# A change to a kernel

A Trainium2 kernel in Tile. Each change is traced through the code before it is run; then its result is given, and at the end why.

## The inputs

From the reference program:

~~~python
D_MODEL = 1024
BATCH = 1
SEQ = 2048
DEPTH = 1
PLE_DIM = 256
D_MIX = D_MODEL
M_HEADS = 4
M_HEAD_DIM = D_MIX // 2 // M_HEADS
M_WIDTH = M_HEADS * M_HEAD_DIM
CHUNK = 64
CONV_WIDTH = 4
F_BIAS_LO = 3.0
F_BIAS_HI = 6.0
A_HEADS = 4
A_HEAD_DIM = (D_MIX - M_WIDTH) // A_HEADS
A_QK_DIM = A_HEAD_DIM // 2
A_WIDTH = A_HEADS * A_HEAD_DIM
ROPE_THETA = 500000.0
ROPE_DIM = A_QK_DIM // 4
Q_BLOCK = 128
D_FF = 4 * D_MODEL
EPS = 1e-6
SPLIT_SIZES = (M_WIDTH, M_WIDTH, M_WIDTH, M_WIDTH, M_HEADS, M_HEADS, A_WIDTH, A_WIDTH, A_WIDTH)
D_IN = 4 * M_WIDTH + 2 * M_HEADS + 3 * A_WIDTH
kernel_name = 'hybrid_mlstm_diffattn_block'
_first_inputs = setup_inputs
_narrow_inputs = setup_inputs
~~~

The reference program's inputs, by name, type and shape:

~~~text
x: float32 [1, 2048, 1024]
p: float32 [1, 1, 2048, 256]
attn_norm_g: float32 [1, 1024]
w_in: float32 [1, 1024, 3592]
conv_w: float32 [1, 4, 1024]
conv_b: float32 [1, 1024]
igate_b: float32 [1, 4]
fgate_b: float32 [1, 4]
mlstm_norm_g: float32 [1, 512]
q_norm_g: float32 [1, 64]
k_norm_g: float32 [1, 64]
lambda_q1: float32 [1, 64]
lambda_k1: float32 [1, 64]
lambda_q2: float32 [1, 64]
lambda_k2: float32 [1, 64]
attn_sub_norm_g: float32 [1, 512]
w_out: float32 [1, 1024, 1024]
mlp_norm_g: float32 [1, 1024]
w_up: float32 [1, 1024, 4096]
w_down: float32 [1, 4096, 1024]
ple_norm_g: float32 [1, 1024]
w_ple_gate: float32 [1, 1024, 1024]
w_ple_proj: float32 [1, 256, 1024]
~~~

## The kernel

This version passes the check below. Parts that the changes do not touch are left out, as marked.

~~~python
from contextlib import ExitStack
import concourse.bass as bass
import concourse.tile as tile
from concourse import mybir
from concourse._compat import with_exitstack
F32 = mybir.dt.float32
F32R = mybir.dt.float32r
BF16 = mybir.dt.bfloat16
AF = mybir.ActivationFunctionType
ALU = mybir.AluOpType
AX = mybir.AxisListType
PSUM = bass.MemoryType.PSUM
DRAM = bass.MemoryType.DRAM
P = 128
D = 1024
S = 2048
KT = D // P
NH = 4
FF = 4096
EPS = 1e-6
T1 = 512
NT1 = S // T1
T2 = 1024
NT2 = S // T2
LAM_INIT = 0.8 - 0.6
QSC = 128.0 ** -0.5
NW, NR, NKT, LEAD = 8, 2, 4, 4
PACE = 0.85
KSD = 1
NKS = 2
FY = 1.2
AHEAD = 1
MOVES = [(("z", "s"), ("z", "ta")), (), (("ta", "s"),), (("z", "s"),)]
ORDER = [("a", 0), ("a", 1), ("a", 2), ("m", 0), ("m", 1), ("a", 3), ("m", 2), ("m", 3)]
@with_exitstack
def hybrid_block(ctx: ExitStack, tc: tile.TileContext, a: dict, out: bass.AP):
    nc = tc.nc
    const = ctx.enter_context(tc.tile_pool(name="const", bufs=1))
    dram = ctx.enter_context(tc.tile_pool(name="dram", bufs=1, space=DRAM))
    shared = ctx.enter_context(tc.tile_pool(name="shared", bufs=1))
    banks = Banks(ctx.enter_context(tc.tile_pool(name="banks", bufs=1, space=PSUM)))
    yT = [dram.tile([D, T2], F32, name=f"yT_d{i}") for i in range(NT2)]
    hd = dram.tile([D, T1], F32, name="h_d")
    qkdr = dram.tile([NH, NT1, P, 4, T1], F32, name="qk_d")
    vdr = dram.tile([NH // 2, NT1, P, 4, 2 * P], F32, name="v_d")
    wbuf = shared.tile([P, 2 * NW * 528], F32R, name="wbuf")
    ubuf = shared.tile([P, 16 * T1], F32R, name="ubuf")
    ybuf = shared.tile([P, 3 * 1024], F32R, name="ybuf")
    pre = shared.tile([P, T1], F32, name="pre")
    acc0 = shared.tile([P, T1], F32, name="acc0")
    rbuf = shared.tile([P, max(4096, 3072 + NR * 528)], F32, name="rbuf")
    ident = const.tile([P, P], F32, name="ident")
    identr = const.tile([P, P], F32R, name="identr")
    identb = const.tile([P, P], BF16, name="identb")
    masks = const.tile([P, 2, P], BF16, name="masksb")
    ones = const.tile([P, P], F32, name="ones")
    nc.vector.memset(ones, 1.0)
    negh = const.tile([P, 1], F32, name="negh")
    g23 = const.tile([P, 3, KT], F32, name="g23")
    nc.vector.memset(negh, -0.5)
    warm = const.tile([P, 1], F32, name="warm")
    nc.scalar.activation(warm, negh, AF.Copy)
    def split(raw, hi, lo, eng=nc.gpsimd):
        nc.scalar.activation(hi, raw, AF.Copy)
        eng.tensor_tensor(out=lo, in0=raw, in1=hi.bitcast(F32), op=ALU.subtract)
    nb = T1 // P
    def rstd_col(sq, pc, v):
        for b in range(nb):
            nc.tensor.matmul(pc[:, b:b + 1], lhsT=sq[:, b * P:(b + 1) * P], rhs=ones[:, 0:1], start=True, stop=True)
        nc.vector.tensor_scalar(out=v, in0=pc[:, 0:nb], scalar1=1.0 / D, scalar2=EPS, op0=ALU.mult, op1=ALU.add)
        nc.gpsimd.tensor_tensor(out=v, in0=v, in1=negh.broadcast_to([P, nb]), op=ALU.pow)
    def spread(v, pb, out_t):
        for b in range(nb):
            nc.vector.tensor_scalar(out=out_t[:, b * P:(b + 1) * P], in0=ident, scalar1=v[:, b:b + 1], scalar2=None,
                                    op0=ALU.mult)
        nc.tensor.matmul(pb, lhsT=ones, rhs=out_t, start=True, stop=True)
        nc.vector.tensor_copy(out_t, pb)
    phase1(tc, a, wbuf, ubuf, rbuf, banks, yT, hd, qkdr, vdr, ident, identr, identb, masks, ones, negh, split, rstd_col, spread, acc0)
    phase2(tc, a, wbuf, ubuf, rbuf, ybuf, pre, acc0, g23, banks, yT, hd, out, split, rstd_col, spread)
def cut(buf, base, *dims, cast=None):
    n = 1
    for d in dims:
        n *= d
    t = buf[:, base:base + n]
    if cast:
        t = t.bitcast(cast)
    if len(dims) == 2:
        t = t.rearrange("p (a b) -> p a b", a=dims[0])
    elif len(dims) == 3:
        t = t.rearrange("p (a b c) -> p a b c", a=dims[0], b=dims[1])
    return t
class Ring:
    def __init__(self, pool):
        self.pool = pool
        self.sets = {}
    def put(self, tag, tiles):
        self.sets[tag] = [tiles, 0]
    def tile(self, shape, dtype, tag=None, name=None, bufs=1):
        tag = tag or name
        if tag not in self.sets:
            b = self.pool.tile([shape[0], bufs] + list(shape[1:]), dtype, name=f"{tag}_r")
            self.put(tag, [b[:, i] for i in range(bufs)])
        e = self.sets[tag]
        t = e[0][e[1] % len(e[0])]
        e[1] += 1
        return t
def mm3(nc, ps, pairs, start=True, stop=True):
    n = len(pairs)
    for i, (lh, ll, rh, rl) in enumerate(pairs):
        nc.tensor.matmul(ps, lhsT=lh, rhs=rh, start=(start and i == 0), stop=False)
        nc.tensor.matmul(ps, lhsT=lh, rhs=rl, start=False, stop=False)
        nc.tensor.matmul(ps, lhsT=ll, rhs=rh, start=False, stop=(stop and i == n - 1))
class Banks:
    def __init__(self, pool):
        self.b = [pool.tile([P, T1], F32, name=f"bank{i}") for i in range(8)]
    def deal(self, **n):
        self.rings, self.at = {}, {}
        i = 0
        for k, c in n.items():
            self.rings[k] = self.b[i:i + c]
            self.at[k] = 0
            i += c
        assert i <= 8
    def move(self, src, dst):
        r = self.rings[src]
        k = self.at[src] % len(r)
        b = r[k]
        self.rings[src] = r[k + 1:] + r[:k]
        self.at[src] = 0
        d = self.rings[dst]
        k = self.at[dst] % len(d)
        self.rings[dst] = d[k:] + [b] + d[:k]
        self.at[dst] = 0
    def tile(self, shape, dtype, tag):
        r = self.rings[tag]
        t = r[self.at[tag] % len(r)]
        self.at[tag] += 1
        return cut(t[0:shape[0]], 0, *shape[1:], cast=None if dtype == F32 else dtype)
def phase1(tc, a, wbuf, ubuf, rbuf, ps, yT, hd, qkdr, vdr, ident, identr, identb, masks, ones, negh, split, rstd_col, spread, acc0):
    nc = tc.nc
    with ExitStack() as ctx:
        pool = lambda name, bufs=1, **k: ctx.enter_context(tc.tile_pool(name=name, bufs=bufs, **k))
        pa = Ring(pool("p1a"))
        pu = Ring(pool("p1u"))
        st = Ring(pool("p1s"))
        pm = Ring(pool("p1m"))
        pc = pool("p1c")
        pw = Ring(None)
        half = NW * 528
        for tag, base in (("whi", 0), ("wlo", half)):
            pw.put(tag, [cut(wbuf, base + i * 528, 2, 264) for i in range(NW)])
        pu.put("xk", [cut(rbuf, i * 1024, KT, P) for i in range(2)])
        pu.put("sq", [cut(rbuf, 2048, KT, P)])
        pw.put("wraw", [cut(rbuf, 3072 + i * 528, 2, 264) for i in range(NR)])
        gcol = pc.tile([P, KT], F32, name="gcol")
        nc.sync.dma_start(gcol, a["attn_g"])
        cw = pc.tile([P, 8, 4], F32, name="cw")
        cb = pc.tile([P, 8], F32, name="cb")
        gb = pc.tile([P, 8], F32, name="gb")
        small = pc.tile([P, 16], F32, name="small")
        mg, sg, le, nlam, mrow = small[:, 0:4], small[:, 4:8], small[:, 8:10], small[:, 10:11], small[0:1, 11:15]
        qkg = pc.tile([P, 2, 64], F32, name="qkg")
        rope = pc.tile([P, 16, 2, 16], F32, name="rope")
        def constants():
            nc.sync.dma_start(ident, a["ident"])
            nc.vector.tensor_copy(identr, ident)
            nc.vector.tensor_copy(identb, ident)
            nc.vector.tensor_tensor(out=sel, in0=ident[:, 0:16], in1=ident[:, 32:48], op=ALU.add)
            nc.sync.dma_start(cw, a["conv_w"])
            nc.sync.dma_start(cb, a["conv_b"])
# ... lines 171 to 180 left out
            mtmp = pa.tile([P, 2 * P], F32, tag="vs", name="vs", bufs=2).rearrange("p (a b) -> p a b", a=2)
            nc.sync.dma_start(mtmp, a["masks"])
            nc.vector.tensor_copy(masks, mtmp)
            lv = pa.tile([P, 2 * P], F32, tag="vs", name="vs", bufs=2).rearrange("p (a b) -> p a b", a=4)
            nc.sync.dma_start(lv, a["lam"].broadcast_to([P, 4, 64]))
            nc.vector.tensor_tensor(out=lv[:, 0:4:2], in0=lv[:, 0:4:2], in1=lv[:, 1:4:2], op=ALU.mult)
            nc.vector.tensor_reduce(out=le, in_=lv[:, 0:4:2], op=ALU.add, axis=AX.X)
            nc.scalar.activation(le, le, AF.Exp)
            nc.vector.tensor_tensor(out=nlam, in0=le[:, 1:2], in1=le[:, 0:1], op=ALU.subtract)
            nc.vector.tensor_scalar(out=nlam, in0=nlam, scalar1=LAM_INIT, scalar2=None, op0=ALU.subtract)
        sel = pc.tile([P, 16], F32R, name="sel")
        tail = pc.tile([P, 8, 3], F32, name="tail")
        nc.vector.memset(tail, 0.0)
        nc.vector.memset(mrow, 0.0)
        C1 = [pc.tile([P, 129], F32, name=f"C1_{h}") for h in range(NH)]
        w_in = a["w_in"]
        Uh = cut(ubuf, 0, 4, KT, P)
        Ul = cut(ubuf, 4096, 4, KT, P)
        gB = gcol.unsqueeze(2).broadcast_to([P, KT, P])
        pl = lambda t: t.rearrange("p a b -> p (a b)")
        def load_w(g, width, first=False):
            r = []
            for k in range(0, KT, 2):
                raw = pw.tile([P, 2, 264], F32, tag="wraw")[:, :, :width]
                hi = pw.tile([P, 2, 264], F32R, tag="whi")
                lo = pw.tile([P, 2, 264], F32R, tag="wlo")
                nc.sync.dma_start(raw, w_in[g, :, k:k + 2, :width])
                hi, lo = hi[:, :, :width], lo[:, :, :width]
                if first and k % 4 == 0:
                    nc.vector.tensor_copy(hi, raw)
                    nc.vector.tensor_tensor(out=lo, in0=raw, in1=hi.bitcast(F32), op=ALU.subtract)
                else:
                    split(raw, hi, lo)
                r += [(hi[:, i], lo[:, i]) for i in range(2)]
            return r
        wseq, wq = [], []
        for kind, j in ORDER:
            if kind == "a":
                wseq += [(8, 264)] + [(8 + g, 256) for g in range(1, 6)]
            else:
                wseq += [(g, 256) for g in (0, 1, 2, 3, 4, 5, 7, 6)]
        def next_w():
            while wseq and len(wq) < 1 + AHEAD:
                wq.append(load_w(*wseq.pop(0)))
            return wq.pop(0)
        def u_front(j, tb):
            if rcol[j] is None:
                rcol[j] = pc.tile([P, 2, 4], F32, name=f"rcol{j}")
                stats.add(j)
            xk = pu.tile([P, KT, P], F32, tag="xk", name="xk")
            start = j == 0 and tb == 0 and j in stats
            if start:
                for k in range(KT):
                    if k % 4 == 0:
                        nc.sync.dma_start(xk[:, k:k + 4], a["x_in"][0, :, k:k + 4])
                    if k == 0:
                        wq.append(load_w(*wseq.pop(0), True))
                    nc.scalar.activation(Uh[:, 0, k], xk[:, k], AF.Copy, scale=gcol[:, k:k + 1])
                    nc.vector.scalar_tensor_tensor(out=Ul[:, 0, k], in0=xk[:, k], scalar=gcol[:, k:k + 1],
                                                   in1=Uh[:, 0, k].bitcast(F32), op0=ALU.mult, op1=ALU.subtract)
            else:
                nc.sync.dma_start(xk, a["x_in"][4 * j + tb])
            acc = None
            if j in stats:
                sq = pu.tile([P, KT, P], F32, tag="sq", name="sq", bufs=1)
                acc = pu.tile([P, P], F32, tag="acc", name="acc", bufs=2)
                nc.scalar.activation(pl(sq), pl(xk), AF.Square)
                n = KT // 2
                while n:
                    o = sq[:, 0:n] if n > 1 else acc.unsqueeze(1)
                    (nc.gpsimd if j > 0 else nc.vector).tensor_tensor(out=o, in0=sq[:, 0:n], in1=sq[:, n:2 * n], op=ALU.add)
                    n //= 2
            if not start:
                nc.vector.tensor_tensor(out=xk, in0=xk, in1=gB, op=ALU.mult)
            return None if start else xk, acc
        def u_back(j, tb, xk, acc):
            if xk is not None:
                split(xk, Uh[:, tb], Ul[:, tb], nc.gpsimd if j and tb % 2 else nc.vector)
            if acc is not None:
                r = rcol[j]
                c = r[:, 0, tb:tb + 1]
                pr = ps.tile([P, 1], F32, "m")
                nc.tensor.matmul(pr, lhsT=acc, rhs=ones[:, 0:1], start=True, stop=True)
                nc.vector.tensor_scalar(out=c, in0=pr, scalar1=1.0 / D, scalar2=EPS, op0=ALU.mult, op1=ALU.add)
                nc.gpsimd.tensor_tensor(out=c, in0=c, in1=negh, op=ALU.pow)
                nc.vector.tensor_scalar(out=r[:, 1, tb:tb + 1], in0=c, scalar1=0.5, scalar2=None, op0=ALU.mult)
        def make_u(j, fronts):
            for tb in range(4):
                u_back(j, tb, *(fronts.pop(0) if fronts else u_front(j, tb)))
            stats.discard(j)
        stats = set()
        rcol = [None] * NT1
        todo = []
        def step_m(n=1):
            while n and todo:
                try:
                    next(todo[0])
                    n -= 1
                except StopIteration:
                    todo.pop(0)
        def flush_m():
            while todo:
                step_m()
        def nat(W, tb, n, z):
            prs = [(Uh[:, tb, k], Ul[:, tb, k], W[k][0][:, :n], W[k][1][:, :n]) for k in range(KT)]
            for q in range(2):
                mm3(nc, z[:, :n], prs[4 * q:4 * q + 4], q == 0, q == 1)
                step_m(1)
                yield 1.4
        def trn(W, m, z):
            b = slice(m * P, (m + 1) * P)
            prs = [(W[k][0][:, b], W[k][1][:, b], Uh[:, :, k], Ul[:, :, k]) for k in range(KT)]
            for q in range(4):
                mm3(nc, z.rearrange("p (a b) -> p a b", a=4), prs[2 * q:2 * q + 2], q == 0, q == 3)
                step_m(1)
                yield 1.4
        cols = [[] for _ in range(NT1)]
        def z_attn(j, ahead):
            late = []
            for g in range(6):
                n = 264 if g == 0 else 256
                if g == 5:
                    ahead()
                W = next_w()
                if g == 0:
                    G = pm.tile([P, 2, NH, 4], F32, tag="G", name="G", bufs=1)
                for tb in range(4):
                    z = ps.tile([P, T1], F32, "z")
# ... lines 309 to 314 left out
                    if g % 3 == 0:
                        vs = pa.tile([P, 2 * P], F32, tag="vs", name="vs", bufs=2)
                        nc.scalar.activation(vs, z[:, 0:256], AF.Copy, scale=r)
                        nc.sync.dma_start(vdr[g // 3, j, :, tb], vs)
                    else:
                        h = 2 * (g // 3) + g % 3 - 1
                        KS = qk_prep(nc, pa, st, 4 * j + tb, z, r, qkg, rope, negh, j < KSD)
                        late.append((KS, qkdr[h, j, :, :, tb * P:(tb + 1) * P]))
                    if len(late) >= NKS or (late and g % 3 == 0):
                        k_out(nc, pa, ps, identr, *late.pop(0), j < KSD)
                if g == 0:
                    todo.append(gates(tc, nc, pm, ps, G, mrow, ident, ones, cols[j]))
            for x in late:
                k_out(nc, pa, ps, identr, *x, j < KSD)
        def z_mlstm(j, ahead):
            rrow = pu.tile([P, T1], F32, tag="row", name="row", bufs=1)
            spread(rcol[j][:, 0], ps.tile([P, T1], F32, "m"), rrow)
            for h in range(NH):
                V1 = pm.tile([P, 4, 129], F32, tag="V1", name="V1", bufs=2)
                og = pm.tile([P, 4, P], F32, tag="og", name="og", bufs=2)
                qk = []
                def vo():
                    W = next_w()
                    for tb in range(4):
                        z = ps.tile([P, T1], F32, "z")
                        yield from nat(W, tb, 256, z)
                        nc.scalar.activation(V1[:, tb, 0:128], z[:, 0:128], AF.Copy, scale=rcol[j][:, 0, tb:tb + 1])
                        nc.scalar.activation(og[:, tb], z[:, 128:256], AF.Tanh, scale=rcol[j][:, 1, tb:tb + 1])
                    nc.vector.memset(V1[:, :, 128:129], 1.0)
                def qkt():
                    W = next_w()
                    for m in range(2):
                        z = ps.tile([P, T1], F32, "z")
                        yield from trn(W, m, z)
                        blk = 4 * m + h
                        zc = pm.tile([P, 3 + T1], F32, tag="zc", name="zc", bufs=2)
# ... lines 351 to 353 left out
                        cv = pm.tile([P, T1], F32, tag="cv", name="cv", bufs=1)
# ... lines 355 to 360 left out
                        th = pm.tile([P, T1], F32, tag="qT" if m == 0 else "kT", name="qkT", bufs=1)
                        nc.scalar.activation(th, cv, AF.Tanh)
                        nc.vector.scalar_tensor_tensor(out=th, in0=th, scalar=1.0, in1=cv, op0=ALU.add, op1=ALU.mult)
                        qk.append(th)
                for part in ((vo, qkt) if h < NH - 1 else (qkt, vo)):
                    if h == NH - 1 and part is vo:
                        ahead()
                    yield from part()
                todo.append(mlstm(tc, nc, pm, ps, st, j, h, qk[0], qk[1], V1, og, cols[j], C1[h], mg[:, h:h + 1], sel,
                                  ident, identb, masks, negh, yT))
        units = [(j, h, tb) for j in range(NT1) for h in range(NH) for tb in range(4)]
        done = set()
        def attention():
            KK, VV, YO, Q, F, B = {}, {}, {}, {}, {}, {}
            n = len(units)
            def load_q(u):
                j, h, tb = units[u]
                qt = pa.tile([P, 2, 2, 2 * P], F32R, tag="QT", name="QT", bufs=2)
                for e in range(2):
                    for d in range(2):
                        nc.sync.dma_start(qt[d * 64:(d + 1) * 64, e].bitcast(F32),
                                          qkdr[h, j, e * 64:(e + 1) * 64, 0:2, tb * P:(tb + 2) * P])
                Q[u] = Q[u + 1] = qt
            for u in range(n + 2):
                fg, bg = iter(()), iter(())
                v = u
                if v < n:
                    j, h, tb = units[v]
                    while j not in done:
                        yield 0.0
                    if v % 2 == 0:
# ... lines 392 to 398 left out
                    if tb == 0:
                        KK[h] = []
                        for jj in range(j + 1):
                            kt = pa.tile([P, 2, T1], F32R, tag="KT", name="kt", bufs=NKT)
                            nc.sync.dma_start(kt.bitcast(F32), qkdr[h, jj, :, 2:4])
                            KK[h].append(kt)
                    F[v] = []
                    fg = attn_front(nc, pa, ps, st, 4 * j + tb, Q.pop(v)[:, :, :, (tb % 2) * P:(tb % 2 + 1) * P], KK[h],
                                    nlam, identb, masks, F[v])
                v = u - 1
                if 0 <= v < n:
                    j, h, tb = units[v]
                    if tb == 0:
                        VV[h] = []
                        for jj in range(j + 1):
                            vt = pa.tile([P, 4, P], F32, tag="V", name="vt", bufs=4)
                            nc.sync.dma_start(vt, vdr[h // 2, jj, :, :, (h % 2) * P:(h % 2 + 1) * P])
                            VV[h].append(vt)
                    B[v] = []
                    bg = attn_back(nc, pa, ps, st, 4 * j + tb, h, F.pop(v), VV[h], ident, negh, B[v])
                live = [fg, bg]
                first = True
                for _ in range(LEAD):
                    for x in fg:
                        yield x
                        break
                while live:
# ... lines 426 to 430 left out
                    if first:
                        first = False
                        v = u - 2
                        if 0 <= v < n:
                            j, h, tb = units[v]
                            if tb == 0:
                                YO[h] = pa.tile([P, T1], F32, tag="yo", name="yo", bufs=1)
                            py = ps.tile([P, P], F32, "ta")
                            nc.tensor.transpose(py, B.pop(v)[0], ident)
                            nc.scalar.activation(YO[h][:, tb * P:(tb + 1) * P], py, AF.Copy, scale=sg[:, h:h + 1])
                            if tb == 3:
                                nc.sync.dma_start(yT[j // 2][(4 + h) * P:(5 + h) * P, (j % 2) * T1:(j % 2 + 1) * T1], YO[h])
        def first_out():
# ... lines 444 to 448 left out
            def load(m):
                raw = pw.tile([P, KT, P], F32, tag="oraw")
                hi = pw.tile([P, KT, P], F32R, tag="ohi")
                lo = pw.tile([P, KT, P], F32R, tag="olo")
                nc.sync.dma_start(raw, a["w_out"][m])
                split(raw, hi, lo)
                return hi, lo
            Y = []
            for k in range(KT):
                raw = pu.tile([P, T1], F32, tag="yraw")
# ... lines 459 to 464 left out
            W = [load(0), load(1)]
            for m in range(KT):
                hi, lo = W.pop(0)
                hm = pu.tile([P, T1], F32, tag="hm")
                nc.sync.dma_start(hm, a["xT"][m * P:(m + 1) * P, 0:T1])
                z = ps.tile([P, T1], F32, "z")
# ... lines 471 to 475 left out
                sq = pu.tile([P, T1], F32, tag="yraw") if m else acc0
# ... lines 477 to 482 left out
        def project():
            fronts = []
            for i, (kind, j) in enumerate(ORDER):
                if i == 0 or j != ORDER[i - 1][1]:
                    make_u(j, fronts)
                def ahead():
                    if i + 1 < len(ORDER) and ORDER[i + 1][1] != j:
                        fronts.extend(u_front(ORDER[i + 1][1], tb) for tb in range(2))
                yield from (z_mlstm if kind == "m" else z_attn)(j, ahead)
                if kind == "a":
                    done.add(j)
            yield from first_out()
        ps.deal(s=1, ta=1, z=4, m=2)
# ... lines 496 to 498 left out
        while 0 not in done:
# ... lines 500 to 525 left out
def gates(tc, nc, pm, ps, G, mrow, ident, ones, cols):
    g = lambda shape, nm: pm.tile(shape, F32, tag="g_" + nm, name="g_" + nm, bufs=1)
# ... lines 528 to 536 left out
    pt = ps.tile([P, 2, P], F32, "m")
# ... lines 538 to 546 left out
    p2 = ps.tile([1, 2, NH, 4], F32, "m")
    nc.tensor.matmul(p2[:, 0], lhsT=ml[:, 127:128], rhs=ident[0:16, 0:16], start=True, stop=True)
    nc.tensor.matmul(p2[:, 1], lhsT=b[:, 127:128], rhs=ident[0:16, 0:16], start=True, stop=True)
    mb = g([1, 2, NH, 4], "mb")
    nc.vector.tensor_copy(mb, p2)
# ... lines 552 to 560 left out
    p3 = ps.tile([16, 2], F32, "m")
    nc.tensor.matmul(p3[:, 0:1], lhsT=mpc_row.rearrange("p a b -> p (a b)"), rhs=ones[0:1, 0:1], start=True, stop=True)
    mc = g([16, 1], "mc")
    nc.vector.tensor_copy(mc, p3[:, 0:1])
    nc.vector.tensor_scalar(out=ml, in0=ml, scalar1=mc, scalar2=None, op0=ALU.max)
    X = q[:, 3]
# ... lines 567 to 570 left out
    X2 = pm.tile([P, P], F32R, tag="g_X", name="g_X", bufs=3)
    nc.vector.tensor_scalar(out=X2, in0=ident, scalar1=0.0, scalar2=None, op0=ALU.mult)
    nc.vector.tensor_copy(X2[0:16], X)
    nc.vector.tensor_tensor(out=X2[32:48], in0=X, in1=X2[0:16].bitcast(F32), op=ALU.subtract)
# ... lines 575 to 578 left out
    dg = g([16, 16], "dg")
    nc.vector.tensor_scalar(out=dg, in0=ident[0:16, 0:16], scalar1=wt[:, 127:128], scalar2=None, op0=ALU.mult)
    nc.vector.tensor_scalar(out=wt, in0=wt, scalar1=QSC, scalar2=None, op0=ALU.mult)
    yield
    p4 = ps.tile([P, 5, 16], F32, "m")
    for i in range(4):
        nc.tensor.transpose(p4[:, i], q[:, i], ident[0:16, 0:16])
    nc.tensor.matmul(p4[:, 4], lhsT=ones[0:16], rhs=dg, start=True, stop=True)
    ct = pm.tile([P, 5, 16], F32, tag="g_ct", name="g_ct", bufs=3)
    nc.vector.tensor_copy(ct, p4)
    cols.extend((X2, ct))
    yield
def mlstm(tc, nc, pm, ps, st, j, h, qT, kT, V1, og, cols, C1, mg, sel, ident, identb, masks, negh, yT):
    X, ct = cols
    N1 = pm.tile([P, 4, 129], F32, tag="N1", name="N1", bufs=1)
    ss = st.tile([P, 4], F32, tag="mss", name="mss", bufs=4)
    for c in range(4):
        r = h * 4 + c
        sl = slice(c * P, (c + 1) * P)
        first = j == 0 and c == 0
        p1 = ps.tile([P, 3, P], F32, "m")
        nc.tensor.matmul(p1[:, 0], lhsT=sel[:, r:r + 1].broadcast_to([P, P]), rhs=X, start=True, stop=False)
        nc.tensor.matmul(p1[:, 0], lhsT=identb, rhs=masks[:, 1], start=False, stop=True)
        nc.tensor.matmul(p1[:, 1], lhsT=kT[:, sl], rhs=qT[:, sl], start=True, stop=True)
        nc.tensor.transpose(p1[:, 2], kT[:, sl], ident)
        Dm = pm.tile([P, P], F32, tag="Dm", name="Dm", bufs=2)
        nc.scalar.activation(Dm, p1[:, 0], AF.Exp, bias=ct[:, 0, r:r + 1])
        nc.vector.scalar_tensor_tensor(out=Dm, in0=p1[:, 1], scalar=QSC, in1=Dm, op0=ALU.mult, op1=ALU.mult)
        kw = pm.tile([P, P], F32, tag="kw", name="kw", bufs=2)
# ... lines 608 to 610 left out
        p2 = ps.tile([P, 3, 129], F32, "m")
        nc.tensor.matmul(p2[:, 0], lhsT=Dm, rhs=V1[:, c], start=True, stop=True)
        if not first:
            nc.tensor.matmul(p2[:, 1], lhsT=qT[:, sl], rhs=C1, start=True, stop=True)
        nc.tensor.matmul(p2[:, 2], lhsT=kw, rhs=V1[:, c], start=True, stop=True)
        if first:
            nc.vector.tensor_copy(N1[:, c], p2[:, 0])
            nc.vector.tensor_copy(C1, p2[:, 2])
        else:
            I1 = pm.tile([P, 129], F32, tag="I1", name="I1", bufs=1)
# ... lines 621 to 623 left out
        scr = pm.tile([P, P], BF16, tag="scr", name="scr", bufs=1)
        nc.scalar.activation(scr, N1[:, c, 0:128], AF.Square, accum_out=ss[:, c:c + 1])
        yield
    dd = st.tile([P, 4], F32, tag="mdd", name="mdd", bufs=4)
# ... lines 628 to 630 left out
    nc.vector.scalar_tensor_tensor(out=dd, in0=dd, scalar=EPS, in1=dd, op0=ALU.mult, op1=ALU.mult)
    nc.vector.scalar_tensor_tensor(out=ss, in0=ss, scalar=1.0 / P, in1=dd, op0=ALU.mult, op1=ALU.add)
    nc.gpsimd.tensor_tensor(out=ss, in0=ss, in1=negh.broadcast_to([P, 4]), op=ALU.pow)
    for c in range(4):
        nc.scalar.activation(N1[:, c, 0:128], N1[:, c, 0:128], AF.Copy, scale=ss[:, c:c + 1])
        nc.vector.scalar_tensor_tensor(out=og[:, c], in0=og[:, c], scalar=1.0, in1=N1[:, c, 0:128],
                                       op0=ALU.add, op1=ALU.mult)
# ... lines 638 to 640 left out
    py = ps.tile([P, 4, P], F32, "m")
    for c in range(4):
        nc.tensor.transpose(py[:, c], og[:, c], ident)
    yo = pm.tile([P, T1], F32, tag="yo", name="yo", bufs=1)
    nc.scalar.activation(yo, py.rearrange("p a b -> p (a b)"), AF.Copy, scale=mg)
    nc.sync.dma_start(yT[j // 2][h * P:(h + 1) * P, (j % 2) * T1:(j % 2 + 1) * T1], yo)
    yield
def qk_prep(nc, pa, st, i, z, r, qkg, rope, negh, on_dve):
    flat = lambda t: t.rearrange("p a b -> p (a b)")
    qn = pa.tile([P, 4, 64], F32, tag="qn", name="qn", bufs=3)
    nc.scalar.activation(flat(qn), z[:, 0:256], AF.Copy, scale=r)
    fresh = "qscr" not in pa.sets
    scr = pa.tile([P, 4, 65], F32, tag="qscr", name="qscr", bufs=1)
    if fresh:
        nc.vector.memset(scr[:, :, 64:65], 64.0 * EPS)
    rn = st.tile([P, 4], F32, tag="rn", name="rn", bufs=4)
    nc.scalar.activation(scr[:, :, 0:64], z[:, 0:256].rearrange("p (a b) -> p a b", a=4), AF.Square, scale=r)
    nc.vector.tensor_reduce(out=rn, in_=scr, op=ALU.add, axis=AX.X)
    nc.gpsimd.tensor_tensor(out=rn, in0=rn, in1=negh.broadcast_to([P, 4]), op=ALU.pow)
    for e in range(4):
        nc.vector.scalar_tensor_tensor(out=qn[:, e], in0=qn[:, e], scalar=rn[:, e:e + 1], in1=qkg[:, e // 2],
# ... lines 662 to 664 left out
    t1 = pa.tile([P, 4, 16], F32, tag="t1", name="t1", bufs=2)
    t2 = pa.tile([P, 4, 16], F32, tag="t2", name="t2", bufs=2)
# ... lines 667 to 670 left out
    KS = pa.tile([P, 4, 2, 64], F32R, tag="KS", name="KS", bufs=NKS)
    if on_dve:
        nc.vector.tensor_copy(KS[:, :, 0], qn)
    else:
        nc.scalar.activation(KS[:, :, 0], qn, AF.Copy)
    nc.vector.tensor_tensor(out=KS[:, :, 1], in0=qn, in1=KS[:, :, 0].bitcast(F32), op=ALU.subtract)
    return KS
def k_out(nc, pa, ps, identr, KS, dst, on_dve):
    pk = ps.tile([P, 4, P], F32R, "m")
    for m in range(4):
        nc.tensor.transpose(pk[:, m], KS[:, m].rearrange("p a b -> p (a b)"), identr)
    ks = pa.tile([P, 4, P], F32R, tag="kst", name="kst", bufs=2)
    if on_dve:
        nc.vector.tensor_copy(ks, pk.bitcast(F32))
    else:
        nc.scalar.activation(ks, pk.bitcast(F32), AF.Copy)
    nc.sync.dma_start(dst, ks.bitcast(F32))
def attn_front(nc, pa, ps, st, i, QT, KK, nlam, identb, masks, out):
    ncol = (i + 1) * P
    sizes = [T1] * (ncol // T1) + ([ncol % T1] if ncol % T1 else [])
    chunks = []
    c0 = 0
    for n in sizes:
        chunks.append((c0, n))
        c0 += n
    nch = len(chunks)
    PP = []
    lp = st.tile([P, 2, 4], F32, tag="lp", name="lp", bufs=3)
    mxp = st.tile([P, 2, 4], F32, tag="mxp", name="mxp", bufs=3)
    mx = st.tile([P, 2], F32, tag="mx", name="mx", bufs=3)
    for m in range(2):
        row, sps = [], []
        for ci, (c0, n) in enumerate(chunks):
            Sp = ps.tile([P, T1], F32, "s")
            rhs = KK[c0 // T1][:, m, 0:n]
            nc.tensor.matmul(Sp[:, 0:n], lhsT=QT[:, 0, m], rhs=rhs, start=True, stop=False)
            if ci == nch - 1:
                nc.tensor.matmul(Sp[:, n - P:n], lhsT=identb, rhs=masks[:, 0], start=False, stop=False)
            nc.tensor.matmul(Sp[:, 0:n], lhsT=QT[:, 1, m], rhs=rhs, start=False, stop=True)
            nc.vector.tensor_reduce(out=mxp[:, m, ci:ci + 1], in_=Sp[:, 0:n], op=ALU.max, axis=AX.X)
            sps.append(Sp)
            if ci < nch - 1:
                yield 0.43
        nc.vector.tensor_reduce(out=mx[:, m:m + 1], in_=mxp[:, m, 0:nch], op=ALU.max, axis=AX.X)
        nc.vector.tensor_scalar(out=mx[:, m:m + 1], in0=mx[:, m:m + 1], scalar1=-0.125, scalar2=None, op0=ALU.mult)
        for ci, (c0, n) in enumerate(chunks):
            pp = pa.tile([P, T1], F32, tag=f"PP{m}", name="pp", bufs=4 * (2 - m))
            nc.scalar.activation(pp[:, 0:n], sps[ci][:, 0:n], AF.Exp, bias=mx[:, m:m + 1], scale=0.125,
                                 accum_out=lp[:, m, ci:ci + 1])
            row.append(pp)
        PP.append(row)
        yield 0.43
    ll = st.tile([P, 2], F32, tag="ll", name="ll", bufs=4)
    nc.vector.tensor_reduce(out=ll, in_=lp[:, :, 0:nch], op=ALU.add, axis=AX.X)
    sc = st.tile([P, 2], F32, tag="sc", name="sc", bufs=3)
    nc.vector.reciprocal(sc[:, 0:1], ll[:, 1:2])
    nc.vector.scalar_tensor_tensor(out=sc[:, 0:1], in0=ll[:, 0:1], scalar=nlam, in1=sc[:, 0:1], op0=ALU.mult, op1=ALU.mult)
    for ci, (c0, n) in enumerate(chunks):
        A = PP[0][ci]
# ... lines 730 to 732 left out
def attn_back(nc, pa, ps, st, i, h, front, VV, ident, negh, out):
    chunks, PP, ll = front
    ats = []
    for ci, (c0, n) in enumerate(chunks):
        A = PP[ci]
        pt = ps.tile([P, T1], F32, "ta")
        for b in range(n // P):
            nc.tensor.transpose(pt[:, b * P:(b + 1) * P], A[:, b * P:(b + 1) * P], ident)
        at = pa.tile([P, T1], F32, tag="at", name="at", bufs=4)
        if ci % 4 < 3:
            nc.scalar.activation(at[:, :n], pt[:, :n], AF.Copy)
        else:
            nc.vector.tensor_copy(at[:, :n], pt[:, :n])
        ats.append(at)
        yield 0.11 * (n // P)
    po = ps.tile([P, P], F32, "ta")
    for kb in range(i + 1):
        if kb and kb % 4 == 0:
            yield 0.88
        nc.tensor.matmul(po, lhsT=ats[kb // 4][:, (kb % 4) * P:(kb % 4 + 1) * P], rhs=VV[kb // 4][:, kb % 4],
                         start=(kb == 0), stop=(kb == i))
    y = pa.tile([P, P], F32, tag="ya", name="ya", bufs=2)
    nc.scalar.activation(y, po, AF.Copy)
    ss = st.tile([P, 2], F32, tag="ass", name="ass", bufs=3)
    scr = pa.tile([P, P], BF16, tag="ascr", name="ascr", bufs=1)
    nc.scalar.activation(scr, y, AF.Square, accum_out=ss[:, 0:1])
    nc.vector.scalar_tensor_tensor(out=ss[:, 1:2], in0=ll[:, 0:1], scalar=EPS, in1=ll[:, 0:1], op0=ALU.mult, op1=ALU.mult)
    nc.vector.scalar_tensor_tensor(out=ss[:, 0:1], in0=ss[:, 0:1], scalar=1.0 / P, in1=ss[:, 1:2], op0=ALU.mult, op1=ALU.add)
    nc.gpsimd.tensor_tensor(out=ss[:, 0:1], in0=ss[:, 0:1], in1=negh, op=ALU.pow)
    nc.gpsimd.tensor_scalar(out=y, in0=y, scalar1=ss[:, 0:1], scalar2=None, op0=ALU.mult)
    out.append(y)
    yield 0.5
def phase2(tc, a, wbuf, ubuf, rbuf, ybuf, pre, acc0, g23, banks, yT, hd, out, split, rstd_col, spread):
    nc = tc.nc
    NP = FF // (2 * P)
    with ExitStack() as ctx:
        pool = lambda name, bufs=1, **k: ctx.enter_context(tc.tile_pool(name=name, bufs=bufs, **k))
        pc = pool("p2")
        pt = pacc = pw = ph = pact = Ring(pc)
        banks.deal(x=4, mm=4)
        pw.put("rawx", [cut(rbuf, 0, 4, T1)])
        pw.put("rawo", [cut(rbuf, i * 1024, 2, T1) for i in range(2)])
        pw.put("raw", [rbuf[:, 2048 + i * T1:2048 + (i + 1) * T1] for i in range(2)])
        pw.put("w", [cut(wbuf, i * 1024, 2, T1) for i in range(6)])
        pc.tile([P, 96], F32, name="gap")
        us = pc.tile([P, 20, 2, T1], F32R, name="U_r")
        ops = [us[:, i] for i in range(20)] + [cut(wbuf, (6 + i) * 1024, 2, T1) for i in range(2)]
        ops += [cut(ubuf, (2 + i) * 1024, 2, T1) for i in range(6)]
        Y11, Y21, T2o, T3o, Y22, T1o, T4o = (ops[4 * i:4 * i + 4] for i in range(7))
        more = pc.tile([P, 4, T1], F32, name="tmp_r")
        pt.put("pre", [pre])
        pt.put("tmp", [rbuf[:, 3072 + i * T1:3072 + (i + 1) * T1] for i in range(2)] + [more[:, i] for i in range(4)] + [pre])
        pact.put("act", [cut(ybuf, i * 1024, 2, T1) for i in range(3)] + [cut(ubuf, i * 1024, 2, T1) for i in range(2)])
        acc2 = pc.tile([P, T1], F32, name="acc2")
        pacc.put("acc2", [acc0, acc2])
        g2, g3 = g23[:, 0:2], g23[:, 2]
        nc.sync.dma_start(g2[:, 0], a["mlp_g"])
        nc.vector.tensor_scalar(out=g2[:, 1], in0=g2[:, 0], scalar1=-1.0, scalar2=None, op0=ALU.mult)
        nc.sync.dma_start(g3, a["ple_g"])
        def act():
            return pact.tile([P, 2, T1], F32R, tag="act")
        def tmp():
            return pt.tile([P, T1], F32, tag="tmp")
        def psum(tag="mm"):
            return banks.tile([P, T1], F32, tag)
        def tt(out, x, y, op, eng=nc.vector):
            eng.tensor_tensor(out=out, in0=x, in1=y, op=op)
        def halves(t, raw, eng=nc.gpsimd):
            split(raw, t[:, 0], t[:, 1], eng)
        def slot():
            return pw.tile([P, 2, T1], F32R, tag="w")
        blocks = lambda s: [(s[:, 0, i * P:(i + 1) * P], s[:, 1, i * P:(i + 1) * P]) for i in range(4)]
        def wsplit(raw):
            s = slot()
            halves(s, raw)
            return blocks(s)
        def wload(src):
            raw = pw.tile([P, T1], F32, tag="raw")
            nc.sync.dma_start(raw, src.rearrange("p a b -> p (a b)"))
            return wsplit(raw)
        def wload8(src):
            raw = pw.tile([P, 2, T1], F32, tag="rawo")
            nc.sync.dma_start(raw.rearrange("p a b -> p (a b)"), src.rearrange("p a b -> p (a b)"))
            i = pw.sets["w"][1] % 6
            if i == 5:
                return wsplit(raw[:, 0]) + wsplit(raw[:, 1])
            v = cut(wbuf, i * 1024, 2, 2, T1)
            split(raw, v[:, :, 0], v[:, :, 1])
            return blocks(slot()) + blocks(slot())
        def prod(p, w, o, start=True, stop=True, on=False):
            n = len(w)
            for i, ((wh, wl), t) in enumerate(zip(w, o)):
                uh, ul = t[:, 0], t[:, 1]
                for q, (l, r) in enumerate(((wh, uh), (wh, ul), (wl, uh))):
                    nc.tensor.matmul(p, lhsT=l, rhs=r, start=start and i == q == 0, stop=stop and i == n - 1 and q == 2,
                                     skip_group_check=on)
        class Pair:
            def __init__(self, src):
                raw = pw.tile([P, 4, T1], F32, tag="rawx")
# ... lines 832 to 847 left out
            def second(self, sink):
# ... lines 849 to 855 left out
                w = wsplit(x12)
                prod(self.a, w, Y21, start=False, on=True)
                sink(0, 0, self.a, tmp())
                w = wsplit(x22)
                prod(self.c, w, T4o, start=False, on=True)
                t = tmp()
                tt(t, self.c, self.u2, ALU.add)
                sink(1, 0, t, t)
                tt(x12, x12, s2, ALU.subtract)
                w = wsplit(x12)
                prod(d, w, Y22, start=False, on=True)
                tt(self.u2, d, self.u2, ALU.add)
                sink(0, 1, self.u2, self.u2)
        def square(acc, h, first):
            if first:
                nc.scalar.activation(acc, h, AF.Square)
            else:
                sq = tmp()
                nc.scalar.activation(sq, h, AF.Square)
                tt(acc, acc, sq, ALU.add, nc.gpsimd)
        def stat(acc, tag="mm"):
            v = pacc.tile([P, 4], F32, tag="rs4", name="rs4", bufs=2)
            rstd_col(acc, psum(tag), v)
            spread(v, psum(tag), acc)
            return acc
        def scaled(out, h, g):
            nc.scalar.activation(out, h, AF.Copy, scale=g)
        def gained(t, h, g):
            nc.scalar.activation(t[:, 0], h, AF.Copy, scale=g)
            stt(t[:, 1], h, g, t[:, 0].bitcast(F32), ALU.mult, ALU.subtract)
        def load_y(hf, j, k0=0, n=KT):
            y = []
            for k in range(k0, k0 + n):
                y.append((T2o + T3o)[k] if j == 0 else act() if k < 5 else (Y22[3], T1o[3], T4o[3])[k - 5])
                raw = pt.tile([P, T1], F32, tag="pre") if hf == 0 and k < 3 else tmp()
                nc.sync.dma_start(raw, yT[hf][k * P:(k + 1) * P, j * T1:(j + 1) * T1])
                halves(y[-1], raw, nc.vector)
            return y
        Ynext = None
        def stt(out, x, s, y, op0, op1):
            nc.vector.scalar_tensor_tensor(out=out, in0=x, scalar=s, in1=y, op0=op0, op1=op1)
        for hf in range(NT2):
            tj = lambda j: slice(hf * T2 + j * T1, hf * T2 + (j + 1) * T1)
            H = [[None, None] for _ in range(KT)]
            accs = [pacc.tile([P, T1], F32, tag="acc2") for _ in range(2)]
            order = [q + 4 * i for q in range(4) for i in range(2)]
            def residual(m, j, y):
                hm = H[m][j] = ph.tile([P, T1], F32, tag="h", name="h", bufs=16)
                nc.sync.dma_start(hm, a["xT"][m * P:(m + 1) * P, tj(j)])
                p = psum()
                prod(p, wload8(a["w_out"][m]), y)
                tt(hm, p, hm, ALU.add)
                square(accs[j], hm, m == 0)
            def first_half(m):
                gained((Y11 if m < 4 else Y21)[m % 4], H[m][0], g2[:, 0, m:m + 1])
            if hf == 0:
                Y = load_y(0, 1)
            else:
# ... lines 914 to 918 left out
                Y = Ynext[1]
            for m in order:
                if hf == 0:
                    hm = H[m][0] = ph.tile([P, T1], F32, tag="h", name="h", bufs=16)
                    nc.sync.dma_start(hm, hd[m * P:(m + 1) * P])
                residual(m, 1, Y)
                if hf == 0:
# ... lines 926 to 928 left out
                if m < 4:
# ... lines 930 to 932 left out
                    stt(t1, H[m][0], gm, hg, ALU.mult, ALU.add)
                else:
                    if q < 3:
                        halves(T1o[q], t1, nc.vector)
# ... lines 937 to 947 left out
            R = []
            def up_sink(hid, make):
                def sink(i, j, src, t):
                    o = make()
                    hid[(i, j)] = o
                    stt(t, src, 0.0, R[j], ALU.max, ALU.mult)
                    nc.scalar.activation(t, t, AF.Square)
                    halves(o, t, nc.vector)
                return sink
            def down(p, hid, q):
                w = wload(a["w_down"][p, q])
                for mi in range(2):
                    m = q + 4 * mi
                    for j in range(2):
                        ps = psum()
                        prod(ps, w[2 * mi:2 * mi + 2], [hid[(i, j)] for i in range(2)])
                        tt(H[m][j], ps, H[m][j], ALU.add)
            hids = []
            for p in range(NP):
# ... lines 967 to 973 left out
                dead = [T2o[3], T3o[3], T2o[2], T3o[2]]
                pr.second(up_sink(hid, act if p < NP - 1 else lambda: dead.pop(0)))
                hids.append(hid)
            accs3 = [pacc.tile([P, T1], F32, tag="acc2") for _ in range(2)]
            PT = [T4o[0:2], T4o[2:4]]
# ... lines 979 to 988 left out
                def part(x, mi, j):
                    if x == 0:
                        pss[(mi, j)] = psum()
                    prod(pss[(mi, j)], ws[x][2 * mi:2 * mi + 2], [hids[x - 2][(i, j)] for i in range(2)], x == 0, x == 1)
# ... lines 993 to 1027 left out
def kernel(**inputs):
# ... lines 1029 to 1057 left out
    masks = np.stack([np.where(q_[None, :] > q_[:, None], -1e30, 0.0),
                      np.where(q_[:, None] > q_[None, :], -1e30, 0.0)], 1).astype(np.float32)
    def stat(m, nm):
        return ca(m.reshape(KT, P, nm, P).transpose(2, 1, 0, 3))
    def quad(m, n):
        return ca(m.reshape(2, 4, P, n, 2, P).transpose(3, 2, 4, 0, 1, 5).reshape(n, P, 4, 4, P))
# ... lines 1064 to 1089 left out
    for name, v in arr.items():
        arrays[f"in_{name}_dram"] = v
        aps[name] = nc.dram_tensor(f"in_{name}_dram", v.shape, mybir.dt.from_np(v.dtype), kind="ExternalInput").ap()
    out = nc.dram_tensor("out_0_dram", (D, S), F32, kind="ExternalOutput").ap()
# ... lines 1094 to 1098 left out
~~~

## The check

Each version is built for the chip and then run in the instruction-level simulator with its race detector on. The run must end, and the outputs must be finite and agree with the reference within bounds. A version can fail by a data race, a semaphore race, a deadlock, NaN or inf, wrong values, a read of memory that it has not written, or a refusal by the build. The simulator fills memory that was never written with NaN and refuses most reads of bytes that still belong to an earlier tile. Tile gives a tile its slot at its first write; tiles of one tag take their slots in the order in which the code first writes them, while other ready work may be reordered; a deadlock over slots is found when the kernel is built. The race detector takes semaphore waits and drains, with what follows from them, as order. Queue order serves between TensorE's matmuls and transposes, except in the row-tile case below; on another engine it does not order a compute instruction's write after an earlier compute instruction's read, whatever the distance. It also counts as data races, when nothing orders them, two engines on one PSUM bank and 32-partition quadrant, reads included; two matmuls from different row tiles of one tiling mode into one bank and quadrant; and two Pool instructions in which different Q7 cores both read or both write the same 16 partitions, the cores being counted from each operand's start partition. A wait on an engine's compute instruction covers its earlier compute instructions. Most reads of SBUF or PSUM bytes last written under another tensor's name are refused, padding included.

## Change 1, to the kernel above

~~~diff
--- before.py
+++ after.py
@@ -43,6 +43,7 @@
     hd = dram.tile([D, T1], F32, name="h_d")
     qkdr = dram.tile([NH, NT1, P, 4, T1], F32, name="qk_d")
     vdr = dram.tile([NH // 2, NT1, P, 4, 2 * P], F32, name="v_d")
+    wsd = dram.tile([14, KT // 2, P, 4, 264], F32, name="ws_d")
     wbuf = shared.tile([P, 2 * NW * 528], F32R, name="wbuf")
     ubuf = shared.tile([P, 16 * T1], F32R, name="ubuf")
     ybuf = shared.tile([P, 3 * 1024], F32R, name="ybuf")
@@ -75,7 +76,7 @@
                                     op0=ALU.mult)
         nc.tensor.matmul(pb, lhsT=ones, rhs=out_t, start=True, stop=True)
         nc.vector.tensor_copy(out_t, pb)
-    phase1(tc, a, wbuf, ubuf, rbuf, banks, yT, hd, qkdr, vdr, ident, identr, identb, masks, ones, negh, split, rstd_col, spread, acc0)
+    phase1(tc, a, wbuf, ubuf, rbuf, banks, yT, hd, qkdr, vdr, wsd, ident, identr, identb, masks, ones, negh, split, rstd_col, spread, acc0)
     phase2(tc, a, wbuf, ubuf, rbuf, ybuf, pre, acc0, g23, banks, yT, hd, out, split, rstd_col, spread)
 def cut(buf, base, *dims, cast=None):
     n = 1
@@ -136,7 +137,7 @@
         t = r[self.at[tag] % len(r)]
         self.at[tag] += 1
         return cut(t[0:shape[0]], 0, *shape[1:], cast=None if dtype == F32 else dtype)
-def phase1(tc, a, wbuf, ubuf, rbuf, ps, yT, hd, qkdr, vdr, ident, identr, identb, masks, ones, negh, split, rstd_col, spread, acc0):
+def phase1(tc, a, wbuf, ubuf, rbuf, ps, yT, hd, qkdr, vdr, wsd, ident, identr, identb, masks, ones, negh, split, rstd_col, spread, acc0):
     nc = tc.nc
     with ExitStack() as ctx:
         pool = lambda name, bufs=1, **k: ctx.enter_context(tc.tile_pool(name=name, bufs=bufs, **k))
@@ -146,9 +147,7 @@
         pm = Ring(pool("p1m"))
         pc = pool("p1c")
         pw = Ring(None)
-        half = NW * 528
-        for tag, base in (("whi", 0), ("wlo", half)):
-            pw.put(tag, [cut(wbuf, base + i * 528, 2, 264) for i in range(NW)])
+        pw.put("ws", [cut(wbuf, i * 1056, 2, 2, 264) for i in range(NW)])
         pu.put("xk", [cut(rbuf, i * 1024, KT, P) for i in range(2)])
         pu.put("sq", [cut(rbuf, 2048, KT, P)])
         pw.put("wraw", [cut(rbuf, 3072 + i * 528, 2, 264) for i in range(NR)])
@@ -198,27 +197,42 @@
         Ul = cut(ubuf, 4096, 4, KT, P)
         gB = gcol.unsqueeze(2).broadcast_to([P, KT, P])
         pl = lambda t: t.rearrange("p a b -> p (a b)")
-        def load_w(g, width, first=False):
+        kept, late_st = set(), []
+        flat4 = lambda t: t.bitcast(F32).rearrange("p a b c -> p (a b) c")
+        def store_w(lag):
+            while len(late_st) > lag:
+                ws, g, k, n = late_st.pop(0)
+                nc.sync.dma_start(wsd[g, k // 2, :, :, :n], flat4(ws)[:, :, :n])
+        def load_w(g, width, keep, first=False):
             r = []
             for k in range(0, KT, 2):
+                ws = pw.tile([P, 2, 2, 264], F32R, tag="ws")
+                hi, lo = ws[:, 0, :, :width], ws[:, 1, :, :width]
+                if g in kept:
+                    store_w(0)
+                    nc.sync.dma_start(flat4(ws)[:, :, :width], wsd[g, k // 2, :, :, :width])
+                    r += [(hi[:, i], lo[:, i]) for i in range(2)]
+                    continue
                 raw = pw.tile([P, 2, 264], F32, tag="wraw")[:, :, :width]
-                hi = pw.tile([P, 2, 264], F32R, tag="whi")
-                lo = pw.tile([P, 2, 264], F32R, tag="wlo")
                 nc.sync.dma_start(raw, w_in[g, :, k:k + 2, :width])
-                hi, lo = hi[:, :, :width], lo[:, :, :width]
                 if first and k % 4 == 0:
                     nc.vector.tensor_copy(hi, raw)
                     nc.vector.tensor_tensor(out=lo, in0=raw, in1=hi.bitcast(F32), op=ALU.subtract)
                 else:
                     split(raw, hi, lo)
                 r += [(hi[:, i], lo[:, i]) for i in range(2)]
+                if keep:
+                    late_st.append((ws, g, k, width))
+                store_w(2)
+            if keep:
+                kept.add(g)
             return r
         wseq, wq = [], []
         for kind, j in ORDER:
             if kind == "a":
-                wseq += [(8, 264)] + [(8 + g, 256) for g in range(1, 6)]
+                wseq += [(8 + g, 256 if g else 264, j == (0 if g >= 3 else 1)) for g in range(6)]
             else:
-                wseq += [(g, 256) for g in (0, 1, 2, 3, 4, 5, 7, 6)]
+                wseq += [(g, 256, j == 0) for g in (0, 1, 2, 3, 4, 5, 7, 6)]
         def next_w():
             while wseq and len(wq) < 1 + AHEAD:
                 wq.append(load_w(*wseq.pop(0)))
@@ -759,7 +773,7 @@
     nc.vector.scalar_tensor_tensor(out=ss[:, 1:2], in0=ll[:, 0:1], scalar=EPS, in1=ll[:, 0:1], op0=ALU.mult, op1=ALU.mult)
     nc.vector.scalar_tensor_tensor(out=ss[:, 0:1], in0=ss[:, 0:1], scalar=1.0 / P, in1=ss[:, 1:2], op0=ALU.mult, op1=ALU.add)
     nc.gpsimd.tensor_tensor(out=ss[:, 0:1], in0=ss[:, 0:1], in1=negh, op=ALU.pow)
-    nc.gpsimd.tensor_scalar(out=y, in0=y, scalar1=ss[:, 0:1], scalar2=None, op0=ALU.mult)
+    nc.vector.tensor_scalar(out=y, in0=y, scalar1=ss[:, 0:1], scalar2=None, op0=ALU.mult)
     out.append(y)
     yield 0.5
 def phase2(tc, a, wbuf, ubuf, rbuf, ybuf, pre, acc0, g23, banks, yT, hd, out, split, rstd_col, spread):
~~~

### Trace

1. The diff, hunk by hunk.
 - `hybrid_block`: adds the DRAM tile `wsd`, [14, 4, 128, 4, 264] F32, and passes it to `phase1`.
 - `phase1` signature: `wsd` after `vdr`.
 - Rings: `whi` and `wlo` (8 slots of 528 each, two halves of `wbuf`) become `ws`, 8 slots of 1056. The name `half` goes.
 - `load_w`: takes `keep`. It splits into `ws[:, 0]` and `ws[:, 1]`, queues stores in `late_st`, and loads a group in `kept` from `wsd`.
 - `wseq`: entries become triples.
 - `attn_back`: the final in-place `tensor_scalar` on `y` moves from Pool to Vector.

2. Arguments. The call has `qkdr, vdr, wsd, ident`, and the definition has the same order. `wseq` entries are (g, width, keep), and `load_w(*wseq.pop(0))` binds them. The first load is `load_w(*wseq.pop(0), True)`, which gives `load_w(8, 264, False, True)`: keep False, first True. `j == (0 if g >= 3 else 1)` at j=0, g=0 is `0 == 1`, so False is right.

3. Ring geometry. `wbuf` has 2*8*528 = 8448 elements. The last `ws` slot begins at 7*1056 = 7392 and ends at 8448, exactly the end. `cut(wbuf, i * 1056, 2, 2, 264)` takes the three-dim branch with a=2, b=2, so c=264. `ws[:, 0, :, :width]` is [128, 2, width], the shape of `raw` and of the former `hi`. No SBUF is added; the new tile is DRAM, 14*4*128*4*264*4 bytes, about 30 MB against 24 GiB of HBM per pair.

4. Shapes of the new DMAs. `flat4(ws)` merges a (step 528) and b (step 264) into one dim of 4 with step 264, which is uniform. `[:, :, :n]` is [128, 4, n]; `wsd[g, k // 2, :, :, :n]` is [128, 4, n]. Index g runs over 0..7 and 8..13, inside 14; k//2 runs over 0..3. Both sides are F32 after the bitcast, so there is no cast on the SP queue, which the Trainium skill reserves for DMAs issued from GpSimd. Partitions come from dim 0 alone and rows stay inside the 264 columns.

5. Are the bytes that matmuls take as F32R still rounded values? `hi` and `lo` are written as F32R by ScalarE, Pool or Vector, then stored and reloaded bit for bit. The same form of load feeds matmuls through `nc.sync.dma_start(kt.bitcast(F32), ...)` in the passing code, which shows that the builder accepts it. The values equal a fresh split because `w_in[g]` does not depend on j: `gcol` scales x in `u_front`, not the weights.

6. The load sequence from ORDER a0 a1 a2 m0 m1 a3 m2 m3:
 - a0: 8, 9, 10 with keep False; 11, 12, 13 with keep True.
 - a1: 8, 9, 10 with keep True; 11, 12, 13 already kept.
 - a2: all six kept.
 - m0: 0,1,2,3,4,5,7,6 with keep True.
 - m1, a3, m2, m3: all kept.

7. Can a late store be issued after its slot has been overwritten? In group 11 the four k steps append entries; `store_w(2)` after k=4 issues k=0, and after k=6 issues k=2. k=4 and k=6 remain. Group 12 at k=0 appends and issues 11's k=4; at k=2 it issues 11's k=6. Slots: group 8 uses 0..3, 9 uses 4..7, 10 uses 0..3, 11 uses 4..7, 12 uses 0..3. Group 11's pending slots 6 and 7 are next written by group 13 at k=4 and k=6, after their stores were issued. The same lag covers every True-to-True step, including 13 to 8 at the a0/a1 border.

8. A False, not-kept load after a True one would be the bad case: `store_w(2)` with a queue of two stores nothing, and the two would stay queued. Step 6 has no such transition. After a1's 10 comes 11, which is kept, and `store_w(0)` empties the queue before its DMA. After m0's 6 comes m1's 0, kept, with the same flush. In that branch the `ws` slot is taken from the ring before the flush, but the first write into it is the DMA after the flush, and it lies in the other half of the ring. The suspicion closes on `if g in kept: store_w(0)`.

9. Is every `wsd` block written before it is read? First kept read: a1 group 11. Its four stores were issued during groups 11 and 12. Group 13's last two stores were issued in a1's group 8. a1's 8, 9, 10 are stored by the flush at a1's 11, and are first read in a2. m0's 0..5 and 7 are stored by lag, 6 by the flush, and are first read in m1. Widths match: group 8 is 264 at store and load, the rest 256, so the unwritten columns 256..263 are never moved. `kept.add(g)` comes after the four k steps, so no group takes the kept branch during the load that stores it.

10. Order. The Trainium skill's DMA page says two DMAs on one queue are not ordered and that the completion semaphore is what orders them. `wsd` is a pool tile, so the framework's access history gives the load a dependence on the store. The store reads `ws` after the writes by ScalarE and Pool (RAW), and the slot's next writer waits for both that DMA and the matmuls (WAR), since all are accesses to the one tile `wbuf`. No hand-made wait or semaphore is involved.

11. Lifetime against the consumers. `next_w` keeps at most two groups: at group n it loads n+1 into the slots of n-1, whose matmuls have already been written in program order. `load_w` still takes four `ws` per group, also in the kept branch, so slots alternate 0..3 and 4..7 as the former pair did. The kept branch takes no `wraw`, which only shifts that ring's index; `wraw` is written before each use.

12. Deadlock. Rings here are fixed cuts of tiles written once as slots, with no slot waits over tags. Every store depends on earlier instructions and every reload on earlier stores, so no cycle forms.

13. Vector `tensor_scalar` on `y`: `y` is [128, 128] F32 in SBUF, in place with identical pattern; `ss[:, 0:1]` is a [P,1] SBUF scalar written by Pool's `pow`. All start at partition 0 and there is one tensor input, so the hang clause about two SBUF inputs in different quadrants does not apply. The pow result crosses engines, and the framework adds that wait. `nc.tensor.transpose(py, B.pop(v)[0], ident)` now waits on Vector.

14. Left-out lines: `first_out` sets the rings `oraw`, `ohi`, `olo`, and its setup lines are not printed, so whether they name `half` cannot be read. The printed use of `half` was only the removed loop. Any later cut of `wbuf` is still the same tile, so overlaps with `ws` stay tracked.

15. Weighing. No printed line gives a fault. The riskiest new access is the reload of `wsd[g, k // 2]` beside the delayed stores; it closes on `store_w(0)` before the load, on the True-to-kept sequence of step 6, and on the tracked DRAM tile. The remaining doubt is the unprinted setup of `first_out`. The forecast is that the version passes.

Verdict before the run: it passes the check (chance of passing: 90 in 100).

### Result

The version passed the check. It also gave the right result on a Trainium2 chip.

## Why change 1 passed

A near version produced NaN or inf:

~~~text
NonfiniteError: ws_d_79 has 131072 nan elements, 100%
~~~

From that version to this one:

~~~diff
--- before.py
+++ after.py
@@ -210,4 +210,5 @@
                 hi, lo = ws[:, 0, :, :width], ws[:, 1, :, :width]
                 if g in kept:
+                    store_w(0)
                     nc.sync.dma_start(flat4(ws)[:, :, :width], wsd[g, k // 2, :, :, :width])
                     r += [(hi[:, i], lo[:, i]) for i in range(2)]
~~~

The weak place is the lag in `store_w(2)`: two stores always stay queued until a later call. In a1, after group 10, its blocks at k=4 and k=6 are still in `late_st`. The next load, group 11, is already in `kept` and reaches `continue` before `store_w(2)`. `kept.add(g)` has by then marked group 10 as stored.

Here `store_w(0)`, ahead of the reload, issues those two stores before any kept group is read. At that point their ring slots 2 and 3 still hold group 10, because group 11 takes slots 4 to 7. The order of calls in the code decides this: a dependence can only tie a read to a store already issued.

The near version lacks that one line. No kept load flushes, so a2's group 10 reads `wsd[10, 2]` before anything wrote it, and the simulator fills such memory with NaN. The message's 131072 elements at 100% equal 128 * 4 * 256, one whole block of width 256, which fits group 10 and rules out the 264-wide group 8. The message names no group, so group 10 at k=4 is likely, from the order of the code. This version passed in the simulator and gave the right result on the chip.

The trace in hindsight. The forecast was right. Step 8 decided it: the queue of two is emptied by `if g in kept: store_w(0)` before the reload.

Step 9 is false in two places. "a1's 8, 9, 10 are stored by the flush at a1's 11": the flush issues only group 10's k=4 and k=6; all of 8 and 9, and 10's k=0 and k=2, go out by lag. "6 by the flush": only its k=4 and k=6 do; k=0 and k=2 go by lag. The conclusion stands.

Step 14 rested on the left-out setup of `first_out`; the pass settles that no name was lost there. It also settles that the build accepts the merged views of step 4.

To carry over. When a change caches data in DRAM with delayed stores and marks a block as cached before its last stores are issued, list every branch that skips the drain and check that the queue is emptied before the first reload and before the source slots are reused.
